# A change to a kernel

A Trainium2 kernel in Tile. Each change is traced through the code before it is run; then its result is given, and at the end why.

## The inputs

From the reference program:

~~~python
D_MODEL = 1024
BATCH = 1
SEQ = 1024
DEPTH = 1
MEM_LEN = 256
NORM_EPS = 1e-6
GDN_HEADS = 8
GDN_DK = 128
GDN_DV = 128
GDN_CONV = 4
GDN_CHUNK = 64
DIFF_HEADS = 8
DIFF_DH = 64
DIFF_Q_BLOCK = 128
MEM_HEADS = 4
MEM_DH = 256
N_BRANCH = 3
GDN_W = GDN_HEADS * GDN_DV
GDN_QKV_W = 2 * GDN_HEADS * GDN_DK + GDN_W
DIFF_W = DIFF_HEADS * 2 * DIFF_DH
MEM_W = MEM_HEADS * MEM_DH
IN_SPLITS = (GDN_QKV_W, GDN_HEADS, GDN_HEADS, GDN_W, DIFF_W, DIFF_W, DIFF_W, DIFF_W, MEM_W, MEM_W, N_BRANCH * D_MODEL)
IN_COLS = sum(IN_SPLITS)
kernel_name = "hybrid_gdn_diffattn_memxattn_gated_merge"
_drawn_inputs = setup_inputs
def setup_inputs(seed: int = 0) -> dict:
    key = jax.random.key(seed)
    ks = jax.random.split(key, 20)
    f32 = jnp.float32
    nrm = lambda k, shape, scale: jax.random.normal(k, shape, f32) * scale
    x = nrm(ks[0], (BATCH, SEQ, D_MODEL), 1.0)
    mem = nrm(ks[1], (BATCH, MEM_LEN, D_MODEL), 1.0)
    pre_norm_w = 1.0 + nrm(ks[2], (DEPTH, D_MODEL), 0.02)
    post_norm_w = 1.0 + nrm(ks[3], (DEPTH, D_MODEL), 0.02)
    w_in = nrm(ks[4], (DEPTH, D_MODEL, IN_COLS), D_MODEL ** -0.5)
    gdn_conv_w = nrm(ks[5], (DEPTH, GDN_CONV, GDN_QKV_W), GDN_CONV ** -0.5)
    gdn_a_log = jnp.log(jax.random.uniform(ks[6], (DEPTH, GDN_HEADS), f32, 1.0, 16.0))
    dt = jnp.exp(jax.random.uniform(ks[7], (DEPTH, GDN_HEADS), f32, math.log(1e-3), math.log(1e-1)))
    gdn_dt_bias = dt + jnp.log(-jnp.expm1(-dt))
    gdn_norm_w = 1.0 + nrm(ks[8], (DEPTH, GDN_DV), 0.02)
    diff_lambda = nrm(ks[9], (DEPTH, 4, DIFF_DH), 0.1)
    diff_norm_w = 1.0 + nrm(ks[10], (DEPTH, 2 * DIFF_DH), 0.02)
    mem_norm_w = 1.0 + nrm(ks[11], (DEPTH, D_MODEL), 0.02)
    w_mem_kv = nrm(ks[12], (DEPTH, D_MODEL, 2 * MEM_W), D_MODEL ** -0.5)
    w_br_gdn = nrm(ks[13], (DEPTH, GDN_W, D_MODEL), GDN_W ** -0.5)
    w_br_diff = nrm(ks[14], (DEPTH, DIFF_W, D_MODEL), DIFF_W ** -0.5)
    w_br_mem = nrm(ks[15], (DEPTH, MEM_W, D_MODEL), MEM_W ** -0.5)
    w_out = nrm(ks[16], (DEPTH, D_MODEL, D_MODEL), D_MODEL ** -0.5)
    return {"x": x, "mem": mem, "pre_norm_w": pre_norm_w, "post_norm_w": post_norm_w, "w_in": w_in, "gdn_conv_w": gdn_conv_w, "gdn_a_log": gdn_a_log, "gdn_dt_bias": gdn_dt_bias, "gdn_norm_w": gdn_norm_w, "diff_lambda": diff_lambda, "diff_norm_w": diff_norm_w, "mem_norm_w": mem_norm_w, "w_mem_kv": w_mem_kv, "w_br_gdn": w_br_gdn, "w_br_diff": w_br_diff, "w_br_mem": w_br_mem, "w_out": w_out}
def setup_inputs(seed=0):
    import zlib
    import numpy as np
    out = dict(_drawn_inputs(seed))
    spreads = {}
    factors = {'post_norm_w': 4.244,
     'gdn_norm_w': 4.863,
     'diff_lambda': 5.746,
     'diff_norm_w': 5.578,
     'mem_norm_w': 8.0}
    for name, (base, spread) in spreads.items():
        noise = np.random.default_rng([zlib.crc32(name.encode()), seed]).standard_normal(out[name].shape)
        drawn = base * np.exp(spread * noise) if base else spread * noise
        out[name] = __import__('jax').numpy.asarray(drawn.astype(out[name].dtype))
    for name, factor in factors.items():
        out[name] = (out[name] * factor).astype(out[name].dtype)
    return out
~~~

## The kernel

This version passes the check below.

~~~python
import math
from contextlib import ExitStack
import concourse.bass as bass
import concourse.tile as tile
from concourse import mybir
from concourse.masks import make_identity
from concourse._compat import with_exitstack
F32 = mybir.dt.float32
F32R = mybir.dt.float32r
AF = mybir.ActivationFunctionType
ALU = mybir.AluOpType
PSUM = bass.MemoryType.PSUM
DRAM = bass.MemoryType.DRAM
P = 128
S = 1024
D = 1024
KT = D // P
NT = S // P
H = 8
MEM = 256
EPS = 1e-6
NEG = -1.0e30
LAM_INIT = 0.8 - 0.6 * math.exp(-0.3 * 0)
C_QKV = 0
C_AB = 3072
C_Z = 3088
C_DQ = C_Z + 1024
C_DK = C_DQ + 1024
C_DV = C_DK + 1024
C_DZ = C_DV + 1024
C_MQ = C_DZ + 1024
C_MZ = C_MQ + 1024
C_G = C_MZ + 1024
def bc(ap, n):
    return ap.unsqueeze(2).to_broadcast([ap.shape[0], ap.shape[1], n])
def bm(ap, m):
    return ap.unsqueeze(1).to_broadcast([ap.shape[0], m, ap.shape[1]])
@with_exitstack
def hybrid_layer_kernel(
    ctx: ExitStack,
    tc: tile.TileContext,
    x, mem, pre_w, post_w, w_in, conv_w, a_log, dt_bias, gdn_w, lam_v, diff_w,
    mem_w, w_kv, w_bg, w_bd, w_bm, w_out, out,
):
    nc = tc.nc
    x, mem, w_in, conv_w, lam_v, w_kv, w_bg, w_bd, w_bm, w_out, out = (
        t[0] for t in (x, mem, w_in, conv_w, lam_v, w_kv, w_bg, w_bd, w_bm, w_out, out)
    )
    def pool(name, bufs=1, space=None):
        kw = {} if space is None else {"space": space}
        return tc.tile_pool(name=name, bufs=bufs, **kw)
    cp = ctx.enter_context(pool("const"))
    hp = ctx.enter_context(pool("hp"))
    yp = ctx.enter_context(pool("yp"))
    op = ctx.enter_context(pool("op"))
    wp = ctx.enter_context(pool("wp"))
    sm = ctx.enter_context(pool("sm"))
    dp = ctx.enter_context(pool("dp", space=DRAM))
    accp = ctx.enter_context(pool("accp", space=PSUM))
    sidp = ctx.enter_context(pool("sidp", space=PSUM))
    uid = [0]
    def nm(s):
        uid[0] += 1
        return f"{s}_{uid[0]}"
    def ot(shape=(P, 8, P), dt=F32):
        return op.tile(list(shape), dt, name=nm("o"), tag="o", bufs=8)
    def qt(shape=(P, S), dt=F32):
        return op.tile(list(shape), dt, name=nm("q"), tag="q", bufs=8)
    def ht():
        return hp.tile([P, D], F32R, name=nm("h"), tag="h", bufs=16)
    def yt(shape=(P, S), dt=F32):
        return yp.tile(list(shape), dt, name=nm("y"), tag="y", bufs=8)
    def acc():
        return accp.tile([P, S], F32, name=nm("acc"), tag="acc", bufs=2)
    def sd():
        return sidp.tile([P, 4, P], F32, name=nm("sd"), tag="sd", bufs=4)
    def small(shape, tag, bufs=2, dt=F32):
        return sm.tile(list(shape), dt, name=nm(tag), tag=tag, bufs=bufs)
    def cst(shape, name, dt=F32):
        return cp.tile(list(shape), dt, name=name, tag=name)
    V, A, G, T = nc.vector, nc.scalar, nc.gpsimd, nc.tensor
    ident = cst([P, P], "ident")
    make_identity(nc, ident)
    tri = cst([P, P], "tri")
    G.memset(tri, 1.0)
    G.affine_select(tri, tri, pattern=[[1, P]], compare_op=ALU.is_ge, fill=0.0, base=0, channel_multiplier=-1)
    mneg = cst([P, P], "mneg")
    G.memset(mneg, 0.0)
    G.affine_select(mneg, mneg, pattern=[[1, P]], compare_op=ALU.is_ge, fill=NEG, base=0, channel_multiplier=-1)
    ones = cst([P, P], "ones")
    G.memset(ones, 1.0)
    mhalf = cst([P, 8], "mhalf")
    G.memset(mhalf, -0.5)
    phalf = cst([P, 8], "phalf")
    G.memset(phalf, 0.5)
    NR = 96 + 8 + 8 + 1 + 1
    xts = [ot((P, D)) for _ in range(NT)]
    for t in range(3):
        nc.sync.dma_start(xts[t], x[t * P:(t + 1) * P, :])
    rows = yt([NR, P])
    nc.sync.dma_start(rows[0:96, :], conv_w.rearrange("j (t p) -> (j t) p", p=P))
    nc.sync.dma_start(rows[96:104, :], pre_w.rearrange("o (t p) -> (o t) p", p=P))
    nc.sync.dma_start(rows[104:112, :], mem_w.rearrange("o (t p) -> (o t) p", p=P))
    nc.sync.dma_start(rows[112:113, :], gdn_w)
    nc.sync.dma_start(rows[113:114, :], diff_w)
    for t in range(3, NT):
        nc.sync.dma_start(xts[t], x[t * P:(t + 1) * P, :])
    cols = cst([P, NR], "cols")
    pr = sd()
    T.transpose(pr[:, 0, :NR], rows, ident[:NR, :NR])
    V.tensor_copy(cols, pr[:, 0, :NR])
    prew = cols[:, 96:104]
    memw = cols[:, 104:112]
    gdnw = cols[:, 112:113]
    dfw = cst([P, 1], "dfw")
    V.tensor_scalar(dfw, cols[:, 113:114], 1.0 - LAM_INIT, None, op0=ALU.mult)
    def rpow(out_, in_, mul, add, half):
        t = small([P, 8], "rp", 4)
        n = in_.shape[-1]
        V.tensor_scalar(t[:, :n], in_, mul, add, op0=ALU.mult, op1=ALU.add)
        G.tensor_tensor(out_, t[:, :n], half[:, :n], op=ALU.pow)
    def wsplit(src):
        shape = list(src.shape)
        raw = wp.tile(shape, F32, name=nm("wr"), tag="wr", bufs=3)
        nc.sync.dma_start(raw, src)
        hi = wp.tile(shape, F32R, name=nm("wh"), tag="wh", bufs=2)
        A.copy(hi, raw)
        lo = wp.tile(shape, F32R, name=nm("wl"), tag="wl", bufs=2)
        V.tensor_tensor(lo, raw, hi.bitcast(F32), op=ALU.subtract)
        return hi, lo
    def wcols(w, j, col, ncol=P):
        return w[j * 512:(j + 1) * 512, col:col + ncol].rearrange("(k p) c -> p k c", p=P)
    threads = []
    def spawn(gen):
        threads.append(gen)
    def tick():
        for g in list(threads):
            if next(g, threads) is threads:
                threads.remove(g)
    def until(cond):
        while not cond():
            tick()
    def flush():
        until(lambda: not threads)
    def pause(n):
        for _ in range(n):
            yield
    def late(n, gen):
        yield from pause(n)
        yield from gen
    def gemm(w, col, hh, hl):
        ps = acc()
        for j in range(2):
            hi, lo = wsplit(wcols(w, j, col))
            for kk in range(4):
                k = 4 * j + kk
                for f in range(2):
                    sl = slice(f * 512, f * 512 + 512)
                    T.matmul(ps[:, sl], lhsT=hi[:, kk], rhs=hh[k][:, sl], start=(k == 0), stop=False)
                    T.matmul(ps[:, sl], lhsT=hi[:, kk], rhs=hl[k][:, sl], start=False, stop=False)
                for f in range(2):
                    sl = slice(f * 512, f * 512 + 512)
                    T.matmul(ps[:, sl], lhsT=lo[:, kk], rhs=hh[k][:, sl], start=False, stop=(k == 7))
                tick()
        return ps
    hh = [ht() for _ in range(KT)]
    hl = [ht() for _ in range(KT)]
    for g4 in range(2):
        xs = []
        for t4 in range(4):
            t = 4 * g4 + t4
            xt = xts[t]
            ss = small([P, 1], "ss", 4)
            A.activation(qt((P, D)), xt, AF.Square, accum_out=ss)
            rs = small([P, 1], "rs", 4)
            rpow(rs, ss, 1.0 / D, EPS, mhalf)
            V.tensor_scalar(xt, xt, rs, None, op0=ALU.mult)
            xs.append(xt)
        for k in range(KT):
            pt = sd()
            for t4 in range(4):
                T.transpose(pt[:, t4], xs[t4][:, k * P:(k + 1) * P], ident)
            sl = slice(g4 * 512, g4 * 512 + 512)
            pf = pt.rearrange("p a b -> p (a b)")
            A.activation(hh[k][:, sl], pf, AF.Copy, scale=prew[:, k:k + 1])
            V.scalar_tensor_tensor(hl[k][:, sl], pf, prew[:, k:k + 1], hh[k][:, sl].bitcast(F32),
                                   op0=ALU.mult, op1=ALU.subtract)
    os = {}
    def channels(n, o, wcol):
        res = qt()
        for b in range(2):
            pt = sd()
            for c4 in range(4):
                T.transpose(pt[:, c4], o[:, 4 * b + c4], ident)
            A.activation(res[:, b * 512:(b + 1) * 512], pt.rearrange("p a b -> p (a b)"), AF.Copy, scale=wcol)
            if b == 0:
                yield
        os[n] = res
    yscr = dp.tile([KT, P, S], F32, name="yscr")
    yh, yl = [], []
    gts = {}
    def zmul(n, zcol, tile_):
        pz = gemm(w_in, zcol + n * P, hh, hl)
        sz = tile_()
        A.activation(sz, pz, AF.Silu)
        until(lambda: n in os)
        V.tensor_tensor(os[n], os[n], sz, op=ALU.mult)
    def gate(bi, n):
        pg = gemm(w_in, C_G + bi * D + n * P, hh, hl)
        gt = xtile()
        A.activation(gt, pg, AF.Sigmoid)
        gts[n] = gt
    def branch(bi, w_b, ahead, beside=None):
        oh, ol = [], []
        for n in range(KT):
            o = os.pop(n)
            hi = yt(dt=F32R)
            A.copy(hi, o)
            lo = ot((P, S), F32R)
            V.tensor_tensor(lo, o, hi.bitcast(F32), op=ALU.subtract)
            oh.append(hi)
            ol.append(lo)
        for n in range(KT):
            if n == 4 and beside:
                spawn(beside())
            for m in range(n + ahead + 1):
                if m < KT and m >= n and m not in gts:
                    gate(bi, m)
            if bi:
                yp_ = xtile()
                nc.sync.dma_start(yp_, yscr[n])
            pb = gemm(w_b, n * P, oh, ol)
            t = gts.pop(n)
            V.tensor_tensor(t, pb, t, op=ALU.mult)
            if bi:
                G.tensor_tensor(t, t, yp_, op=ALU.add)
            if bi < 2:
                nc.sync.dma_start(yscr[n], t)
            else:
                new = (lambda: qt((P, S), F32R)) if n < 4 else ht
                hi, lo = new(), new()
                A.copy(hi, t)
                V.tensor_tensor(lo, t, hi.bitcast(F32), op=ALU.subtract)
                yh.append(hi)
                yl.append(lo)
    with ExitStack() as gx:
        gp = gx.enter_context(pool("gp"))
        def vtile(shape=(P, S), dt=F32):
            return gp.tile(list(shape), dt, name=nm("v"), tag="v", bufs=4)
        def et(shape=(P, 512), dt=F32):
            return gp.tile(list(shape), dt, name=nm("e"), tag="e", bufs=3)
        wab = et((P, KT, 2, 16), F32R)
        raw = et((P, KT, 16))
        nc.sync.dma_start(raw, w_in[:, C_AB:C_AB + 16].rearrange("(k p) c -> p k c", p=P))
        A.copy(wab[:, :, 0], raw)
        V.tensor_tensor(wab[:, :, 1], raw, wab[:, :, 0].bitcast(F32), op=ALU.subtract)
        pab = acc()
        for k in range(KT):
            for f in range(2):
                sl = slice(f * 512, f * 512 + 512)
                w2 = wab[:, k].rearrange("p a b -> p (a b)")
                T.matmul(pab[:32, sl], lhsT=w2, rhs=hh[k][:, sl], start=(k == 0), stop=False)
                T.matmul(pab[:32, sl], lhsT=w2, rhs=hl[k][:, sl], start=False, stop=(k == 7))
        ab = gp.tile([P, NT, 16], F32, name="ab")
        hdt = cst([P, 2, 8], "hdt")
        nc.sync.dma_start(hdt[:, 0], a_log.to_broadcast([P, 8]))
        nc.sync.dma_start(hdt[:, 1], dt_bias.to_broadcast([P, 8]))
        nea = cst([P, 8], "nea")
        def hc(name):
            return gp.tile([P, 8, NT], F32, name=name)
        beta, negG, negeG, eGl, eLG = (hc(n) for n in ("beta", "negG", "negeG", "eGl", "eLG"))
        gscr = dp.tile([64, P], F32, name="gscr")
        ready = set()
        def decays():
            abT = vtile((32, S))
            A.copy(abT, pab[:32])
            yield
            pt = sd()
            pv = pt.rearrange("p a b -> p (a b)")[:, :256].rearrange("p (c e) -> p c e", e=32)
            for c in range(NT):
                T.transpose(pv[:, c], abT[:, c * P:(c + 1) * P], ident[:32, :32])
            ab0 = et((P, NT, 16))
            A.copy(ab0, pv[:, :, 0:16])
            V.tensor_tensor(ab, pv[:, :, 16:32], ab0, op=ALU.add)
            A.activation(nea, hdt[:, 0], AF.Exp)
            V.tensor_scalar(nea, nea, -1.0, None, op0=ALU.mult)
            yield
            scratch = et((P, 6, 8, NT))
            gg, xa, e, s, u, acc_s = (scratch[:, n] for n in range(6))
            aT = ab[:, :, 0:8].rearrange("p c h -> p h c")
            bT = ab[:, :, 8:16].rearrange("p c h -> p h c")
            A.activation(beta, bT, AF.Exp, scale=-1.0)
            V.tensor_scalar(beta, beta, 1.0, None, op0=ALU.add)
            V.reciprocal(beta, beta)
            V.tensor_tensor(xa, aT, bc(hdt[:, 1], NT), op=ALU.add)
            V.tensor_scalar(e, xa, -1.0, None, op0=ALU.mult)
            V.tensor_tensor(e, e, xa, op=ALU.min)
            A.activation(e, e, AF.Exp)
            V.tensor_scalar(u, e, 2.0, None, op0=ALU.add)
            V.reciprocal(u, u)
            V.tensor_tensor(s, e, u, op=ALU.mult)
            V.tensor_tensor(u, s, s, op=ALU.mult)
            V.tensor_scalar(acc_s, u, 1.0 / 19, 1.0 / 17, op0=ALU.mult, op1=ALU.add)
            for n in (15, 13, 11, 9, 7, 5, 3, 1):
                V.tensor_tensor(acc_s, acc_s, u, op=ALU.mult)
                V.tensor_scalar(acc_s, acc_s, 1.0 / n, None, op0=ALU.add)
            V.tensor_tensor(acc_s, acc_s, s, op=ALU.mult)
            V.tensor_scalar(xa, xa, 0.0, None, op0=ALU.max)
            V.tensor_scalar(acc_s, acc_s, 2.0, None, op0=ALU.mult)
            V.tensor_tensor(xa, xa, acc_s, op=ALU.add)
            V.tensor_tensor(gg, xa, bc(nea, NT), op=ALU.mult)
            gflat = gg.rearrange("p h c -> p (h c)")
            yield from pause(4)
            pg = sd()
            T.matmul(pg[:, 0, :64], lhsT=tri, rhs=gflat, start=True, stop=True)
            T.matmul(pg[:, 1, :64], lhsT=ones, rhs=gflat, start=True, stop=True)
            T.matmul(pg[:64, 2, :], lhsT=gflat, rhs=tri, start=True, stop=True)
            f64 = lambda t: t.rearrange("p h c -> p (h c)")
            V.tensor_scalar(f64(negG), pg[:, 0, :64], -1.0, None, op0=ALU.mult)
            A.activation(f64(negeG), pg[:, 0, :64], AF.Exp)
            A.activation(f64(eGl), pg[:, 1, :64], AF.Exp)
            V.tensor_scalar(negeG, negeG, -1.0, None, op0=ALU.mult)
            V.tensor_tensor(f64(eLG), pg[:, 1, :64], f64(negG), op=ALU.add)
            A.activation(eLG, eLG, AF.Exp)
            gT = et((64, P))
            A.copy(gT, pg[:64, 2, :])
            nc.sync.dma_start(gscr, gT)
            ready.add("decays")
        spawn(decays())
        def conv_head(col, tile_):
            t = (col - C_QKV) // P
            ps = gemm(w_in, col, hh, hl)
            a = tile_((P, S))
            wj = lambda j: cols[:, j * 24 + t:j * 24 + t + 1]
            A.activation(a, ps, AF.Copy, scale=wj(3))
            for s_ in (1, 2, 3):
                V.scalar_tensor_tensor(a[:, s_:], ps[:, :S - s_], wj(3 - s_), a[:, s_:],
                                       op0=ALU.mult, op1=ALU.add)
            A.activation(a, a, AF.Silu)
            return a
        fj, nk = hc("fj"), hc("nk")
        lscr = [dp.tile([4, 4, 8, 32, 32], F32, name=nm("lscr")) for _ in range(2)]
        xscr = [dp.tile([2, 4, 4, 8, 32, 32], F32, name=nm("xscr")) for _ in range(2)]
        def transposed(src, b, ps):
            for c4 in range(4):
                c = 4 * b + c4
                T.transpose(ps[:, c4], src[:, c * P:(c + 1) * P], ident)
        def squares(src, ss):
            for b in range(2):
                ps = sd()
                transposed(src, b, ps)
                sq = et((P, 4, P))
                A.activation(sq, ps, AF.Square)
                V.tensor_reduce(ss[:, 4 * b:4 * b + 4], sq, axis=mybir.AxisListType.X, op=ALU.add)
                yield
        def decay(h, gm):
            nc.sync.dma_start(gm, gscr[8 * h:8 * h + 8, :].rearrange("c i -> (c i)").partition_broadcast(P))
            yield from pause(2)
            V.tensor_tensor(gm, gm, bm(mneg, 8), op=ALU.add)
            yield from pause(1)
            for c in range(8):
                A.activation(gm[:, c], gm[:, c], AF.Exp, bias=negG[:, h, c:c + 1])
        def chunk_products(b, dst, kT, rt, gm, diag=None):
            pl = sd()
            for c4 in range(4):
                cs = slice((4 * b + c4) * P, (4 * b + c4 + 1) * P)
                T.matmul(pl[:, c4], lhsT=kT[:, cs], rhs=rt[:, cs], start=True, stop=True)
            bs = slice(4 * b, 4 * b + 4)
            V.tensor_tensor(dst[:, bs], pl, gm[:, bs], op=ALU.mult)
            if diag is not None:
                tmp = et((P, 4, P))
                V.tensor_tensor(tmp, pl, bm(ident, 4), op=ALU.mult)
                V.tensor_reduce(diag[:, bs], tmp, axis=mybir.AxisListType.X, op=ALU.add)
        kT, LTs, XT, vs, qs = {}, {}, {}, {}, {}
        pre = {}
        def key(h):
            kT[h] = conv_head(C_QKV + 1024 + h * P, yt)
            spawn(key_side(h))
        def key_side(h):
            while "decays" not in ready:
                yield
            yield from pause(3)
            L = LTs[h] = ot()
            yield from decay(h, L)
            ssk = small([P, 8], "ssk")
            for b in range(2):
                chunk_products(b, L, kT[h], kT[h], L, ssk)
                yield
            V.tensor_scalar(fj[:, h], ssk, EPS, None, op0=ALU.add)
            V.reciprocal(fj[:, h], fj[:, h])
            V.tensor_tensor(fj[:, h], fj[:, h], beta[:, h], op=ALU.mult)
            G.tensor_tensor(L, L, bc(fj[:, h], P), op=ALU.mult)
            rpow(nk[:, h], ssk, 1.0, EPS, phalf)
            yield
            for b in range(4):
                sl = slice(32 * b, 32 * b + 32)
                nc.sync.dma_start(lscr[h // 4][b, h % 4].rearrange("c j i -> j c i"), L[sl, :, sl])
            ready.add(("key", h))
        def inverses(g):
            while not all(("key", 4 * g + h4) in ready for h4 in range(4)):
                yield
            nb = qt((P, 32, 32))
            xb = qt((P, 32, 32))
            yield
            nc.sync.dma_start(nb, lscr[g].rearrange("b h c j i -> (b h c) j i"))
            G.memset(xb, 0.0)
            G.memset(xb.rearrange("p i c -> p (i c)")[:, 0:1024:33], 1.0)
            tmp = yt((P, 256))
            yield from pause(2)
            for j in range(31):
                m, n = 31 - j, j + 1
                tv = tmp[:, :m * n].rearrange("p (i c) -> p i c", c=n)
                V.tensor_tensor(tv, bc(nb[:, j, j + 1:32], n), bm(xb[:, j, 0:n], m), op=ALU.mult)
                V.tensor_tensor(xb[:, j + 1:32, 0:n], xb[:, j + 1:32, 0:n], tv, op=ALU.subtract)
                if 5 < j < 26 or j % 2:
                    yield
            V.tensor_copy(nb.rearrange("p c i -> p i c"), xb)
            yield
            nc.sync.dma_start(xscr[g][0].rearrange("b h c j i -> (b h c) j i"), nb)
            nc.sync.dma_start(xscr[g][1].rearrange("b h c j i -> (b h c) j i"), xb)
            yield
            for h4 in (0, 2):
                yield from combine(g, h4)
        def combine(g, h4):
            hs = (4 * g + h4, 4 * g + h4 + 1)
            Xd = yt((P, 2, 8, 64))
            G.memset(Xd, 0.0)
            for n, h in enumerate(hs):
                XT[h] = qt((P, 8, P))
                G.memset(XT[h], 0.0)
            yield
            for n, h in enumerate(hs):
                for b in range(4):
                    sl = slice(32 * b, 32 * b + 32)
                    nc.sync.dma_start(XT[h][sl, :, sl], xscr[g][0, b, h4 + n].rearrange("c j i -> j c i"))
                    if b < 3:
                        cs = slice(32 * (b % 2), 32 * (b % 2) + 32)
                        nc.sync.dma_start(Xd[sl, n, :, cs], xscr[g][1, b, h4 + n].rearrange("c i j -> i c j"))
            yield from pause(3)
            full = lambda p_: p_.rearrange("p a b -> p (a b)")
            pair = lambda p_: full(p_).rearrange("p (n c i) -> p n c i", n=2, c=8)
            both = [(n, c, LTs[hs[n]], XT[hs[n]]) for n in range(2) for c in range(8)]
            W = et((P, 2, 8, 32))
            w0, w1 = pair(sd()), pair(sd())
            for n, c, L, X in both:
                T.matmul(w0[32:64, n, c], lhsT=L[0:32, c, 32:64], rhs=Xd[0:32, n, c, 0:32], start=True, stop=True)
                T.matmul(w1[96:128, n, c], lhsT=L[64:96, c, 96:128], rhs=Xd[64:96, n, c, 0:32], start=True, stop=True)
            V.tensor_copy(W[32:64], w0[32:64])
            A.copy(W[96:128], w1[96:128])
            yield
            x0, x1 = pair(sd()), pair(sd())
            for n, c, L, X in both:
                T.matmul(x0[0:32, n, c], lhsT=W[32:64, n, c], rhs=X[32:64, c, 32:64], start=True, stop=True)
                T.matmul(x0[32:64, n, c], lhsT=X[32:64, c, 32:64], rhs=W[32:64, n, c], start=True, stop=True)
                T.matmul(x1[64:96, n, c], lhsT=W[96:128, n, c], rhs=X[96:128, c, 96:128], start=True, stop=True)
            V.tensor_scalar(Xd[32:64, :, :, 0:32], x0[32:64], -1.0, None, op0=ALU.mult)
            for n, h in enumerate(hs):
                V.tensor_scalar(XT[h][0:32, :, 32:64], x0[0:32, n], -1.0, None, op0=ALU.mult)
                A.activation(XT[h][64:96, :, 96:128], x1[64:96, n], AF.Copy, scale=-1.0)
            yield
            W2 = yt((P, 2, 8, 64))
            half = lambda p_: full(p_).rearrange("p (c i) -> p c i", c=8)
            for n, h in enumerate(hs):
                p2 = half(sd())
                for c in range(8):
                    T.matmul(p2[64:128, c], lhsT=LTs[h][0:64, c, 64:128], rhs=Xd[0:64, n, c], start=True, stop=True)
                A.copy(W2[64:128, n], p2[64:128])
            yield
            for n, h in enumerate(hs):
                p3 = half(sd())
                for c in range(8):
                    T.matmul(p3[0:64, c], lhsT=W2[64:128, n, c], rhs=XT[h][64:128, c, 64:128], start=True, stop=True)
                V.tensor_scalar(XT[h][0:64, :, 64:128], p3[0:64], -1.0, None, op0=ALU.mult)
            yield
            ready.update(("inv", h) for h in hs)
        def val(h):
            vs[h] = conv_head(C_QKV + 2048 + h * P, vtile)
            spawn(val_side(h))
        def val_side(h):
            yield from pause(5)
            v3 = vs[h].rearrange("p (c d) -> p c d", d=P)
            for b in range(2):
                pv_ = sd()
                transposed(vs[h], b, pv_)
                bs = slice(4 * b, 4 * b + 4)
                V.tensor_tensor(v3[:, bs], pv_, bc(nk[:, h, bs], P), op=ALU.mult)
                yield
            vs[h] = v3
            ready.add(("val", h))
        def qry(h):
            qs[h] = conv_head(C_QKV + h * P, ot)
            spawn(qry_side(h))
        def qry_side(h):
            AT = ot()
            yield from decay(h, AT)
            ssq = small([P, 8], "ssq", 4)
            yield from squares(qs[h], ssq)
            eg = [et() for _ in range(2)]
            for f in range(2):
                nc.sync.dma_start(eg[f], gscr[8 * h + 4 * f:8 * h + 4 * f + 4, :].rearrange("c i -> (c i)").partition_broadcast(P))
            yield from pause(2)
            for b in range(2):
                chunk_products(b, AT, kT[h], qs[h], AT)
                A.activation(eg[b], eg[b], AF.Exp)
                yield
            for f in range(2):
                sl = slice(f * 512, f * 512 + 512)
                G.tensor_tensor(qs[h][:, sl], qs[h][:, sl], eg[f], op=ALU.mult)
            pre[h] = (AT, ssq)
            yield
            ready.add(("qry", h))
        def scan(h0):
            hs = (h0, h0 + 1)
            while not all((w, h) in ready for w in ("val", "qry", "inv") for h in hs):
                yield
            sso = {h: small([P, 8], "sso", 4) for h in hs}
            St = {}
            for c in range(8):
                cs = slice(c * P, (c + 1) * P)
                kd, So = {}, dict(St)
                pa = sd()
                for n, h in enumerate(hs):
                    if c:
                        T.matmul(pa[:, n], lhsT=kT[h][:, cs], rhs=So[h], start=True, stop=True)
                for n, h in enumerate(hs):
                    if c < 7:
                        T.transpose(pa[:, 2 + n], kT[h][:, cs], ident)
                for n, h in enumerate(hs):
                    if c:
                        V.scalar_tensor_tensor(vs[h][:, c], pa[:, n], negeG[:, h, c:c + 1], vs[h][:, c],
                                               op0=ALU.mult, op1=ALU.add)
                    if c < 7:
                        kd[h] = small([P, P], "kd", 2)
                        A.activation(kd[h], pa[:, 2 + n], AF.Copy, scale=eLG[:, h, c:c + 1])
                yield
                py = sd()
                for n, h in enumerate(hs):
                    T.matmul(py[:, n], lhsT=XT[h][:, c], rhs=vs[h][:, c], start=True, stop=True)
                yv = small([P, 2, P], "yv", 2)
                for n, h in enumerate(hs):
                    V.tensor_scalar(yv[:, n], py[:, n], fj[:, h, c:c + 1], None, op0=ALU.mult)
                yield
                if c < 7:
                    for n, h in enumerate(hs):
                        T.matmul(py[:, 2 + n], lhsT=kd[h], rhs=yv[:, n], start=True, stop=True)
                po = sd()
                for n, h in enumerate(hs):
                    if c:
                        T.matmul(po[:, n], lhsT=qs[h][:, cs], rhs=So[h], start=True, stop=False)
                    T.matmul(po[:, n], lhsT=pre[h][0][:, c], rhs=yv[:, n], start=(c == 0), stop=True)
                for n, h in enumerate(hs):
                    if c < 7:
                        St[h] = small([P, P], f"St{n}", 2)
                        if c:
                            V.scalar_tensor_tensor(St[h], So[h], eGl[:, h, c:c + 1], py[:, 2 + n],
                                                   op0=ALU.mult, op1=ALU.add)
                        else:
                            V.tensor_copy(St[h], py[:, 2 + n])
                for n, h in enumerate(hs):
                    A.copy(vs[h][:, c], po[:, n])
                    A.activation(po[:, n], po[:, n], AF.Square, accum_out=sso[h][:, c:c + 1])
                yield
            for h in hs:
                ssq = pre[h][1]
                V.tensor_scalar(ssq, ssq, P * EPS, P * EPS * EPS, op0=ALU.mult, op1=ALU.add)
                V.scalar_tensor_tensor(sso[h], sso[h], 1.0 / P, ssq, op0=ALU.mult, op1=ALU.add)
                G.tensor_tensor(sso[h], sso[h], mhalf, op=ALU.pow)
                G.tensor_tensor(vs[h], vs[h], bc(sso[h], P), op=ALU.mult)
                spawn(late(4, channels(h, vs[h], gdnw)))
        def scans():
            for h0 in range(0, H, 2):
                yield from scan(h0)
        def blocks():
            for g in range(2):
                yield from inverses(g)
        spawn(blocks())
        spawn(scans())
        for h in range(4):
            key(h)
        for h0 in (0, 2):
            for step in (val, qry):
                step(h0)
                step(h0 + 1)
        for h in range(4, 8):
            key(h)
        for h0 in (4, 6):
            for step in (val, qry):
                step(h0)
                step(h0 + 1)
        for n in range(6):
            zmul(n, C_Z, yt)
        flush()
    xp = ctx.enter_context(pool("xp"))
    def xtile():
        return xp.tile([P, S], F32, name=nm("x"), tag="x", bufs=6)
    for n in range(6, KT):
        zmul(n, C_Z, xtile)
    gate(0, 0)
    branch(0, w_bg, 1)
    base = xtile()
    ii = xp.tile([P, S], mybir.dt.int32, name="ii", tag="x", bufs=6)
    G.iota(ii, pattern=[[1, S]], base=-896, channel_multiplier=-1)
    G.tensor_copy(base, ii)
    G.tensor_scalar(base, base, 8.0, None, op0=ALU.mult)
    G.affine_select(base, base, pattern=[[-1, S]], compare_op=ALU.is_ge, fill=NEG, base=896, channel_multiplier=1)
    lv = xp.tile([P, 4, 64], F32, name="lv", tag="x", bufs=6)
    nc.sync.dma_start(lv, lam_v.rearrange("a b -> (a b)").partition_broadcast(P))
    pr2 = xp.tile([P, 2, 64], F32, name="pr2", tag="x", bufs=6)
    V.tensor_tensor(pr2[:, 0], lv[:, 0], lv[:, 1], op=ALU.mult)
    V.tensor_tensor(pr2[:, 1], lv[:, 2], lv[:, 3], op=ALU.mult)
    l2 = small([P, 2], "l2", 1)
    V.tensor_reduce(l2, pr2, axis=mybir.AxisListType.X, op=ALU.add)
    A.activation(l2, l2, AF.Exp)
    nlam = cst([P, 1], "nlam")
    V.tensor_tensor(nlam, l2[:, 1:2], l2[:, 0:1], op=ALU.subtract)
    V.tensor_scalar(nlam, nlam, LAM_INIT, None, op0=ALU.subtract)
    def copy_head(col):
        ps = gemm(w_in, col, hh, hl)
        a = xtile()
        A.copy(a, ps)
        return a
    LO, HI = slice(0, 64), slice(64, 128)
    def split_k(col):
        ps = gemm(w_in, col, hh, hl)
        res = []
        for a, b in ((LO, HI), (HI, LO)):
            t = yt(dt=F32R)
            A.copy(t[a], ps[a])
            V.tensor_tensor(t[b], ps[a], t[a].bitcast(F32), op=ALU.subtract)
            res.append(t)
        return res
    def split_q(col, h):
        ps = gemm(w_in, col, hh, hl)
        f = 2.0 ** (h + 1)
        res = []
        ql = xp.tile([P, S], F32R, name=nm("ql"), tag="x", bufs=6)
        for a, b in ((LO, HI), (HI, LO)):
            t = yt(dt=F32R)
            A.activation(t[a], ps[a], AF.Copy, scale=f)
            A.activation(t[b], ps[a], AF.Copy, scale=f)
            V.scalar_tensor_tensor(ql[a], ps[a], f, t[a].bitcast(F32), op0=ALU.mult, op1=ALU.subtract)
            res.append(t)
        return res, ql
    def diff_side(h, q2, ql, k2, vT):
        l0 = small([P, 8], "l0")
        sso = small([P, 8], "dso")
        scl = 0.125 * 2.0 ** -(h + 1)
        s, mxs = {}, {}
        def scores(i, m):
            w = (i + 1) * P
            off = 896 - i * P
            if m == 0:
                mxs[i] = small([P, 2, 2], "mx", 4)
                if w <= 512:
                    both = ot((P, 2, 512))
                    s[i] = [both[:, 0], both[:, 1]]
                else:
                    s[i] = [ot((P, S)), ot((P, S))]
            st, mx = s[i][m], mxs[i]
            r = (LO, HI)[m]
            cuts = (0, 384, w) if w == 640 else (0, w) if w <= 512 else (0, 512, w)
            for j, (u, e) in enumerate(zip(cuts, cuts[1:])):
                ps = sd().rearrange("p a b -> p (a b)")
                T.matmul(ps[:, :e - u], lhsT=q2[m][:, i * P:(i + 1) * P], rhs=k2[m][:, u:e],
                         start=True, stop=False)
                T.matmul(ps[:, :e - u], lhsT=ql[r, i * P:(i + 1) * P], rhs=k2[m][r, u:e],
                         start=False, stop=True)
                V.tensor_tensor_reduce(st[:, u:e], ps[:, :e - u], base[:, off + u:off + e], 1.0,
                                       NEG if u == 0 else mx[:, 0, m:m + 1], op0=ALU.add, op1=ALU.max,
                                       accum_out=mx[:, j, m:m + 1])
            return w > 512
        def weights(i):
            w = (i + 1) * P
            s0, s1 = s[i]
            ng = small([P, 2], "ng", 4)
            V.tensor_scalar(ng, mxs[i][:, (w - 1) // 512], -scl, None, op0=ALU.mult)
            l1 = small([P, 1], "l1", 4)
            A.activation(s0[:, :w], s0[:, :w], AF.Exp, bias=ng[:, 0:1], scale=scl, accum_out=l0[:, i:i + 1])
            A.activation(s1[:, :w], s1[:, :w], AF.Exp, bias=ng[:, 1:2], scale=scl, accum_out=l1)
            c1 = small([P, 1], "c1", 4)
            V.reciprocal(c1, l1)
            V.scalar_tensor_tensor(c1, c1, l0[:, i:i + 1], nlam, op0=ALU.mult, op1=ALU.mult)
            V.scalar_tensor_tensor(s0[:, :w], s1[:, :w], c1, s0[:, :w], op0=ALU.mult, op1=ALU.add)
        def tokens(vt, b):
            pvv = sd()
            for c4 in range(4):
                c = 4 * b + c4
                T.transpose(pvv[:, c4], vT[:, c * P:(c + 1) * P], ident)
            A.copy(vt[:, 4 * b:4 * b + 4], pvv)
        def turn(i, b):
            pT = s[i][1].rearrange("p (a b) -> p a b", b=P)
            n = min(4, i + 1 - b)
            pp = sd()
            for c4 in range(n):
                T.transpose(pp[:, c4], s[i][0][:, (b + c4) * P:(b + c4 + 1) * P], ident)
            if b == 0:
                A.copy(pT[:, b:b + n], pp[:, :n])
            else:
                V.tensor_copy(pT[:, b:b + n], pp[:, :n])
        def values(i):
            pT = s[i][1].rearrange("p (a b) -> p a b", b=P)
            po = sd()
            for c in range(i + 1):
                T.matmul(po[:, 0], lhsT=pT[:, c], rhs=vt[:, c], start=(c == 0), stop=(c == i))
            A.copy(o[:, i], po[:, 0])
            A.activation(po[:, 0], po[:, 0], AF.Square, accum_out=sso[:, i:i + 1])
        while h and ("diff", h - 1) not in ready:
            yield
        for i in range(NT + 2):
            if i < NT:
                if scores(i, 0):
                    yield
                scores(i, 1)
                weights(i)
                if i:
                    yield
            if i == 1:
                vt = ot()
                tokens(vt, 0)
                tokens(vt, 1)
                o = ot()
            if 1 <= i <= NT:
                turn(i - 1, 0)
                yield
                if i > 4:
                    turn(i - 1, 4)
                    yield
            if i >= 2:
                values(i - 2)
                if i < NT + 1:
                    yield
        V.tensor_tensor(l0, l0, l0, op=ALU.mult)
        V.tensor_scalar(l0, l0, EPS, None, op0=ALU.mult)
        V.scalar_tensor_tensor(sso, sso, 1.0 / P, l0, op0=ALU.mult, op1=ALU.add)
        G.tensor_tensor(sso, sso, mhalf, op=ALU.pow)
        G.tensor_tensor(o, o, bc(sso, P), op=ALU.mult)
        ready.add(("diff", h))
        yield from pause(5)
        yield from channels(h, o, dfw)
    mh, ml = [], []
    def mem_norm():
        mts = []
        for t in range(2):
            mt = qt((P, D))
            nc.sync.dma_start(mt, mem[t * P:(t + 1) * P, :])
            mts.append(mt)
        for _ in range(2):
            mh.append(qt((P, 4, MEM), F32R))
            ml.append(qt((P, 4, MEM), F32R))
        yield from pause(4)
        sq = qt((P, D))
        for mt in mts:
            ss = small([P, 1], "ss", 4)
            A.activation(sq, mt, AF.Square, accum_out=ss)
            rs = small([P, 1], "rs", 4)
            rpow(rs, ss, 1.0 / D, EPS, mhalf)
            yield
            V.tensor_scalar(mt, mt, rs, None, op0=ALU.mult)
            yield
        for k2 in range(4):
            pt = sd()
            for kk in range(2):
                for t in range(2):
                    T.transpose(pt[:, 2 * kk + t], mts[t][:, (2 * k2 + kk) * P:(2 * k2 + kk + 1) * P], ident)
            for kk in range(2):
                k = 2 * k2 + kk
                src = pt[:, 2 * kk:2 * kk + 2].rearrange("p a b -> p (a b)")
                A.activation(mh[k // 4][:, k % 4], src, AF.Copy, scale=memw[:, k:k + 1])
                V.scalar_tensor_tensor(ml[k // 4][:, k % 4], src, memw[:, k:k + 1],
                                       mh[k // 4][:, k % 4].bitcast(F32), op0=ALU.mult, op1=ALU.subtract)
            yield
    for h in range(H):
        k2 = split_k(C_DK + h * P)
        q2, ql = split_q(C_DQ + h * P, h)
        if h >= 2:
            zmul(h - 2, C_DZ, xtile)
        vT = copy_head(C_DV + h * P)
        spawn(diff_side(h, q2, ql, k2, vT))
    zmul(H - 2, C_DZ, xtile)
    for n in range(3):
        gate(1, n)
    zmul(H - 1, C_DZ, xtile)
    branch(1, w_bd, 1, mem_norm)
    mk = [[ot((P, 4, MEM), F32R) for _ in range(2)] for _ in range(2)]
    flush()
    for n in range(KT):
        pm = acc()
        for j in range(2):
            hi, lo = wsplit(wcols(w_kv, j, n * P))
            for kk in range(4):
                T.matmul(pm[:, :MEM], lhsT=hi[:, kk], rhs=mh[j][:, kk], start=(j + kk == 0), stop=False)
                T.matmul(pm[:, :MEM], lhsT=hi[:, kk], rhs=ml[j][:, kk], start=False, stop=False)
                T.matmul(pm[:, :MEM], lhsT=lo[:, kk], rhs=mh[j][:, kk], start=False, stop=(j == 1 and kk == 3))
        hi, lo = (t[:, n % 4] for t in mk[n // 4])
        A.copy(hi, pm[:, :MEM])
        V.tensor_tensor(lo, pm[:, :MEM], hi.bitcast(F32), op=ALU.subtract)
    mv = [[ot((P, D), F32R) for _ in range(2)] for _ in range(2)]
    for f in range(2):
        pm = acc()
        for k in range(KT):
            hi, lo = wsplit(w_kv[k * P:(k + 1) * P, D + f * 512:D + (f + 1) * 512])
            for t in range(2):
                ts_ = slice(t * P, (t + 1) * P)
                T.matmul(pm[:, t * 512:(t + 1) * 512], lhsT=mh[k // 4][:, k % 4, ts_], rhs=hi, start=(k == 0), stop=False)
                T.matmul(pm[:, t * 512:(t + 1) * 512], lhsT=mh[k // 4][:, k % 4, ts_], rhs=lo, start=False, stop=False)
                T.matmul(pm[:, t * 512:(t + 1) * 512], lhsT=ml[k // 4][:, k % 4, ts_], rhs=hi, start=False, stop=(k == 7))
        for t in range(2):
            hi, lo = (m[:, f * 512:(f + 1) * 512] for m in mv[t])
            A.copy(hi, pm[:, t * 512:(t + 1) * 512])
            V.tensor_tensor(lo, pm[:, t * 512:(t + 1) * 512], hi.bitcast(F32), op=ALU.subtract)
    def split_head(col):
        ps = gemm(w_in, col, hh, hl)
        hi, lo = yt(dt=F32R), yt(dt=F32R)
        A.copy(hi, ps)
        V.tensor_tensor(lo, ps, hi.bitcast(F32), op=ALU.subtract)
        return hi, lo
    PASSES = ((0, 0), (0, 1), (1, 0))
    def mem_side(h, q2):
        while h and ("mem", h - 1) not in ready:
            yield
        pT = [[yt(dt=F32R) for _ in range(2)] for _ in range(2)]
        pms = {}
        def scores(i2):
            ps = sd().rearrange("p (a b) c -> p a (b c)", a=2)
            for a in range(2):
                i = 2 * i2 + a
                for d in range(2):
                    n = 2 * h + d
                    for u, v in PASSES:
                        T.matmul(ps[:, a], lhsT=q2[d][u][:, i * P:(i + 1) * P], rhs=mk[n // 4][v][:, n % 4],
                                 start=(d + u + v == 0), stop=(d + u == 2))
            mx = small([P, 2], "mmx", 4)
            V.tensor_reduce(mx, ps, axis=mybir.AxisListType.X, op=ALU.max)
            V.tensor_scalar(mx, mx, -1.0 / 16, None, op0=ALU.mult)
            pm = pms[i2] = xp.tile([P, 2, MEM], F32, name=nm("pm"), tag="x", bufs=6)
            lm = small([P, 2], "lm", 4)
            for a in range(2):
                A.activation(pm[:, a], ps[:, a], AF.Exp, bias=mx[:, a:a + 1], scale=1.0 / 16,
                             accum_out=lm[:, a:a + 1])
            V.reciprocal(lm, lm)
            G.tensor_tensor(pm, pm, bc(lm, MEM), op=ALU.mult)
        def turn(i2):
            pp = sd()
            for mt in range(2):
                for a in range(2):
                    T.transpose(pp[:, 2 * mt + a], pms[i2][:, a, mt * P:(mt + 1) * P], ident)
            for mt in range(2):
                src = pp[:, 2 * mt:2 * mt + 2].rearrange("p a b -> p (a b)")
                hi, lo = (t[:, i2 * 256:(i2 + 1) * 256] for t in pT[mt])
                A.copy(hi, src)
                V.tensor_tensor(lo, src, hi.bitcast(F32), op=ALU.subtract)
        yield from pause(2)
        for i2 in range(6):
            if i2 < 4:
                scores(i2)
                yield
            if i2 >= 2:
                turn(i2 - 2)
                yield
        for d in range(2):
            r = qt()
            cs = slice(h * 256 + d * P, h * 256 + (d + 1) * P)
            for f in range(2):
                sl = slice(f * 512, f * 512 + 512)
                po = sd().rearrange("p a b -> p (a b)")
                for mt in range(2):
                    for u, v in PASSES:
                        T.matmul(po, lhsT=mv[mt][u][:, cs], rhs=pT[mt][v][:, sl],
                                 start=(mt + u + v == 0), stop=(mt + u == 2))
                A.copy(r[:, sl], po)
                yield
            os[2 * h + d] = r
        ready.add(("mem", h))
    wh, wl = [], []
    def out_half(k, f):
        sl = slice(f * 512, f * 512 + 512)
        raw = wp.tile([P, 512], F32, name=nm("wr"), tag="wr", bufs=3)
        nc.sync.dma_start(raw, w_out[k * P:(k + 1) * P, sl])
        A.copy(wh[k][:, sl], raw)
        V.tensor_tensor(wl[k][:, sl], raw, wh[k][:, sl].bitcast(F32), op=ALU.subtract)
    def out_weights():
        for k in range(4):
            wh.append(ht())
            wl.append(ht())
            for f in range(2):
                out_half(k, f)
                yield from pause(2)
    for h in range(4):
        spawn(mem_side(h, [split_head(C_MQ + h * 256 + d * P) for d in range(2)]))
        if h:
            for n in (2 * h - 2, 2 * h - 1):
                zmul(n, C_MZ, xtile)
    for n in range(2):
        gate(2, n)
    for n in (6, 7):
        zmul(n, C_MZ, xtile)
    branch(2, w_bm, 3, out_weights)
    flush()
    for k in range(4, KT):
        wh.append(yt(dt=F32R))
        wl.append(ot((P, D), F32R))
        for f in range(2):
            out_half(k, f)
    pw = xtile()
    nc.sync.dma_start(pw, post_w.to_broadcast([P, D]))
    def finish(t, po):
        ts_ = slice(t * P, (t + 1) * P)
        xr = xtile()
        nc.sync.dma_start(xr, x[ts_, :])
        res = xtile()
        rs = small([P, 1], "frs", 2)
        A.activation(res, po, AF.Square, accum_out=rs)
        rpow(rs, rs, 1.0 / D, EPS, mhalf)
        V.scalar_tensor_tensor(res, po, rs, pw, op0=ALU.mult, op1=ALU.mult)
        G.tensor_tensor(res, res, xr, op=ALU.add)
        nc.sync.dma_start(out[ts_, :], res)
    def products(po, t, ks):
        ts_ = slice(t * P, (t + 1) * P)
        for k in ks:
            for lt, rt in ((yh, wh), (yh, wl), (yl, wh)):
                for f in range(2):
                    T.matmul(po[:, f * 512:(f + 1) * 512], lhsT=lt[k][:, ts_], rhs=rt[k][:, f * 512:(f + 1) * 512],
                             start=(k == 0 and lt is yh and rt is wh), stop=(k == 7 and lt is yl))
    pos = [acc(), acc()]
    for t in range(2):
        products(pos[t], t, range(4))
    for t in range(2):
        products(pos[t], t, range(4, KT))
        finish(t, pos[t])
    for t in range(2, NT):
        po = acc()
        products(po, t, range(KT))
        finish(t, po)
_INS = ["x", "mem", "pre_norm_w", "post_norm_w", "w_in", "gdn_conv_w", "gdn_a_log", "gdn_dt_bias", "gdn_norm_w",
        "diff_lambda", "diff_norm_w", "mem_norm_w", "w_mem_kv", "w_br_gdn", "w_br_diff", "w_br_mem", "w_out"]
_OUT = (1, 1024, 1024)
def kernel(**inputs):
    import numpy as _np
    import concourse.bacc as _bacc
    from concourse.bass_utils import run_bass_kernel_spmd as _run
    nc = _bacc.Bacc("TRN2", target_bir_lowering=False, num_devices=1)
    arrays, args = {}, []
    for name in _INS:
        a = _np.ascontiguousarray(inputs[name])
        arrays[f"in_{name}_dram"] = a
        args.append(nc.dram_tensor(f"in_{name}_dram", a.shape, mybir.dt.from_np(a.dtype), kind="ExternalInput").ap())
    args.append(nc.dram_tensor("out_0_dram", _OUT, F32, kind="ExternalOutput").ap())
    with tile.TileContext(nc) as tc:
        hybrid_layer_kernel(tc, *args)
    r = _run(nc, [arrays], core_ids=[0])
    return r.results[0]["out_0_dram"]
~~~

## The check

Each version is built for the chip and then run in the instruction-level simulator with its race detector on. The run must end, and the outputs must be finite and agree with the reference within bounds. A version can fail by a data race, a semaphore race, a deadlock, NaN or inf, wrong values, a read of memory that it has not written, or a refusal by the build. The simulator fills memory that was never written with NaN and refuses most reads of bytes that still belong to an earlier tile. Tile gives a tile its slot at its first write; tiles of one tag take their slots in the order in which the code first writes them, while other ready work may be reordered; a deadlock over slots is found when the kernel is built. The race detector takes semaphore waits and drains, with what follows from them, as order. Queue order serves between TensorE's matmuls and transposes, except in the row-tile case below; on another engine it does not order a compute instruction's write after an earlier compute instruction's read, whatever the distance. It also counts as data races, when nothing orders them, two engines on one PSUM bank and 32-partition quadrant, reads included; two matmuls from different row tiles of one tiling mode into one bank and quadrant; and two Pool instructions in which different Q7 cores both read or both write the same 16 partitions, the cores being counted from each operand's start partition. A wait on an engine's compute instruction covers its earlier compute instructions. Most reads of SBUF or PSUM bytes last written under another tensor's name are refused, padding included.

## Change 1, to the kernel above

~~~diff
--- before.py
+++ after.py
@@ -89,6 +89,10 @@
     G.affine_select(mneg, mneg, pattern=[[1, P]], compare_op=ALU.is_ge, fill=NEG, base=0, channel_multiplier=-1)
     ones = cst([P, P], "ones")
     G.memset(ones, 1.0)
+    blk = cst([P, 4, 32], "blk")
+    G.memset(blk, 1.0)
+    G.affine_select(blk, blk, pattern=[[-32, 4], [0, 32]], compare_op=ALU.is_ge, fill=0.0, base=0, channel_multiplier=1)
+    G.affine_select(blk, blk, pattern=[[32, 4], [0, 32]], compare_op=ALU.is_ge, fill=0.0, base=31, channel_multiplier=-1)
     mhalf = cst([P, 8], "mhalf")
     G.memset(mhalf, -0.5)
     phalf = cst([P, 8], "phalf")
@@ -368,9 +372,10 @@
             bs = slice(4 * b, 4 * b + 4)
             V.tensor_tensor(dst[:, bs], pl, gm[:, bs], op=ALU.mult)
             if diag is not None:
-                tmp = et((P, 4, P))
-                V.tensor_tensor(tmp, pl, bm(ident, 4), op=ALU.mult)
-                V.tensor_reduce(diag[:, bs], tmp, axis=mybir.AxisListType.X, op=ALU.add)
+                for c4 in range(4):
+                    c = 4 * b + c4
+                    V.tensor_tensor_reduce(pl[:, c4], pl[:, c4], ident, 1.0, 0.0, op0=ALU.mult, op1=ALU.add,
+                                           accum_out=diag[:, c:c + 1])
         kT, LTs, XT, vs, qs = {}, {}, {}, {}, {}
         pre = {}
         def key(h):
@@ -436,29 +441,44 @@
                     if b < 3:
                         cs = slice(32 * (b % 2), 32 * (b % 2) + 32)
                         nc.sync.dma_start(Xd[sl, n, :, cs], xscr[g][1, b, h4 + n].rearrange("c i j -> i c j"))
+            WX = et((P, 2, 2, 4, 32))
+            Wd, Xs = WX[:, 0], WX[:, 1]
+            for n in range(2):
+                for p_ in range(2):
+                    nc.sync.dma_start(Xs[:, n, 2 * p_:2 * p_ + 2],
+                                      xscr[g][0, 2 * p_ + 1, h4 + n].rearrange("(q a) j i -> (a j) q i", a=4))
             yield from pause(3)
             full = lambda p_: p_.rearrange("p a b -> p (a b)")
-            pair = lambda p_: full(p_).rearrange("p (n c i) -> p n c i", n=2, c=8)
-            both = [(n, c, LTs[hs[n]], XT[hs[n]]) for n in range(2) for c in range(8)]
-            W = et((P, 2, 8, 32))
-            w0, w1 = pair(sd()), pair(sd())
-            for n, c, L, X in both:
-                T.matmul(w0[32:64, n, c], lhsT=L[0:32, c, 32:64], rhs=Xd[0:32, n, c, 0:32], start=True, stop=True)
-                T.matmul(w1[96:128, n, c], lhsT=L[64:96, c, 96:128], rhs=Xd[64:96, n, c, 0:32], start=True, stop=True)
-            V.tensor_copy(W[32:64], w0[32:64])
-            A.copy(W[96:128], w1[96:128])
-            yield
-            x0, x1 = pair(sd()), pair(sd())
-            for n, c, L, X in both:
-                T.matmul(x0[0:32, n, c], lhsT=W[32:64, n, c], rhs=X[32:64, c, 32:64], start=True, stop=True)
-                T.matmul(x0[32:64, n, c], lhsT=X[32:64, c, 32:64], rhs=W[32:64, n, c], start=True, stop=True)
-                T.matmul(x1[64:96, n, c], lhsT=W[96:128, n, c], rhs=X[96:128, c, 96:128], start=True, stop=True)
+            XB = yt((P, 8, 4, 32))
+            V.tensor_tensor(XB, Xs.rearrange("p n g i -> p (n g) i").unsqueeze(2).to_broadcast([P, 8, 4, 32]),
+                            bm(blk.rearrange("p a i -> p (a i)"), 8).rearrange("p m (a i) -> p m a i", a=4), op=ALU.mult)
+            Wb = et((P, 2, 2, P))
+            pq = [(p_, q) for p_ in range(2) for q in range(2)]
+            for n, h in enumerate(hs):
+                w = sd()
+                for p_, q in pq:
+                    ks, c4 = slice(64 * p_, 64 * p_ + 32), slice(4 * q, 4 * q + 4)
+                    T.matmul(w[:, 2 * p_ + q], lhsT=LTs[h][ks, c4, 64 * p_ + 32:64 * p_ + 64], rhs=Xd[ks, n, c4, 0:32],
+                             start=True, stop=True)
+                V.tensor_tensor(Wb[:, n], w[:, 0:2], bm(blk.rearrange("p a i -> p (a i)"), 2), op=ALU.mult)
+                for a in range(4):
+                    sl = slice(32 * a, 32 * a + 32)
+                    A.copy(Wd[sl, n], w[sl, :, sl])
+                yield
+            x0 = full(sd()).rearrange("p (n c i) -> p n c i", n=2, c=8)
+            for n in range(2):
+                for p_, q in pq:
+                    c4, m = slice(4 * q, 4 * q + 4), 2 * p_ + q
+                    if p_ == 0:
+                        T.matmul(x0[32:64, n, c4], lhsT=Xs[:, n, m], rhs=Wb[:, n, q], start=True, stop=True)
+                    T.matmul(x0[64 * p_:64 * p_ + 32, n, c4], lhsT=Wd[:, n, m],
+                             rhs=XB[:, 4 * n + m].rearrange("p a i -> p (a i)"), start=True, stop=True)
             V.tensor_scalar(Xd[32:64, :, :, 0:32], x0[32:64], -1.0, None, op0=ALU.mult)
             for n, h in enumerate(hs):
                 V.tensor_scalar(XT[h][0:32, :, 32:64], x0[0:32, n], -1.0, None, op0=ALU.mult)
-                A.activation(XT[h][64:96, :, 96:128], x1[64:96, n], AF.Copy, scale=-1.0)
-            yield
-            W2 = yt((P, 2, 8, 64))
+                A.activation(XT[h][64:96, :, 96:128], x0[64:96, n], AF.Copy, scale=-1.0)
+            yield
+            W2 = XB.rearrange("p g a i -> p (g a i)").rearrange("p (n c i) -> p n c i", n=2, c=8)
             half = lambda p_: full(p_).rearrange("p (c i) -> p c i", c=8)
             for n, h in enumerate(hs):
                 p2 = half(sd())
~~~

### Trace

1. The diff, hunk by hunk.
 - Hunk 1 adds constant `blk` [128, 4, 32], made by one `G.memset` and two `affine_select`.
 - Hunk 2 is in `chunk_products`. The `et` scratch and `tensor_reduce` go, and four `tensor_tensor_reduce` per half write back into the PSUM tile `pl` with `accum_out` in `diag`.
 - Hunk 3 is in `combine`.
   - `WX` (tag e) holds `Wd` and `Xs`, and four DMAs fill `Xs`.
   - `XB` (tag y) and `Wb` (tag e) are new.
   - The 32-row matmuls that wrote `w0` and `w1` become four wide matmuls per head into one `w` (tag sd).
   - `x0` now takes all second products and `x1` is gone.
   - `W2` becomes a view of `XB`.
   - One more yield is taken.

2. Is `blk` the intended mask? The first select keeps p - 32a >= 0. The second keeps 31 - p + 32a >= 0. At p=0 only a=0 stays; at p=70 only a=2 (70-64=6, 31-6=25); at p=127 only a=3. So `blk` is 1 exactly where p//32 == a. The memset writes every element first.

3. Is the diagonal reduction legal and complete? `pl` is PSUM and `ident` is SBUF, so there is one PSUM tensor input, and the output is fp32 in PSUM. For b=0, c runs 0..3; for b=1, 4..7; all eight columns of `ssk` are written before `fj` reads them. The earlier `V.tensor_tensor(dst[:, bs], pl, gm[:, bs]...)` has read `pl` before it is overwritten, and the overlap in the tile gives a tracked dependency. Each column starts at 0.0 and sums one nonzero term. This closes.

4. Does `Xs` hold the right blocks? The source `xscr[g][0, 2 * p_ + 1, h4 + n]` is [8, 32, 32], with c = 4q + a. Partition 32a + j has DRAM step 32 throughout, since a steps 1024 = 32*32. So `Xs[32a+j, n, 2p+q, i]` is the transposed inverse block 1 or 3 of chunk 4q+a. All 128 partitions, both n and all four m are written. The DRAM read after the `xscr` write is on a tracked tile.

5. Is `XB` right? It has 8*4*32 = 1024 floats, the y slot's 4 KiB. Its operands have three free dims: steps (32, 0, 1) and (0, 32, 1). `XB[p, g, a, i]` is `Xs` where p//32 == a, else 0, a block-diagonal operand of K=128. Both inputs start at partition 0, so the quadrant warning for two SBUF inputs does not bite.

6. The wide first products, by hand, for n=0:
 - (p_,q) = (0,0): `ks` = 0:32, `c4` = 0:4, lhsT is [32, 4*32] so M=128, rhs N=128, output `w[:, 0]`.
 - (0,1): `ks` = 0:32, output `w[:, 1]`.
 - (1,0): `ks` = 64:96, output `w[:, 2]`.
 - (1,1): `ks` = 64:96, output `w[:, 3]`.
 Values: `w[32a+i', m, 32a'+i]` is useful on a = a', which both the mask and the `w[sl, :, sl]` copies pick. The arithmetic is what the old `w0` and `w1` gave.

7. What do these four share in PSUM? `sd()` is `[P, 4, P]` fp32, 4*128*4 = 2048 bytes per partition, exactly one bank. All four outputs span partitions 0..127, so all four quadrants of that one bank are written. The operands of (0,1) start at SBUF partition 0 with K=32, which is row tile 0. The operands of (1,0) start at partition 64 with K=32, which is row tile 64. Both have M=128, so they are the same tiling mode. The Trainium skill's PSUM page says different row tiles may not access one bank at the same time and that software must synchronise them; it records error 1004, or silently wrong sums, for one bank and quadrant.

8. Does anything put a wait between (0,1) and (1,0)? Their columns are disjoint (128:256 against 256:384), neither reads the other's result, and both are TensorE instructions, so only queue order stands between them. The check exempts row tiles from queue order. Inputs of (1,0), `LTs[h]` and `Xd[64:96]`, come from DMAs and GpSimd, Vector or Scalar writes, none of which follows matmul (0,1). The readers of `w` come after all four. The removed code put rows 0:32 into `w0` and rows 64:96 into `w1`, separate `sd` tiles and thus separate banks. That separation is gone, and nothing printed replaces it. The TensorE page also describes such tiles as running concurrently, about 4 ns apart. The suspicion holds: an unordered same-bank, same-quadrant pair, repeated for each head.

9. Remaining places: `x0`. Its matmuls use K=128 (`Xs`, `Wd`, `Wb` and `XB` over all partitions), so there is one row tile, with outputs at 32:64, 0:32 and 64:96. `x0[32:64]` = `Xs` transposed times masked W, giving the a' block of each chunk; `Wd` times `XB` gives the transposed form. No row tile conflict. `Wd` is written on all four quadrants for m 0..3.

10. `w` is read by Vector (`Wb`) and Scalar (`Wd`) in one bank. Those are two engines on one tile in one bank, which Tile serialises. `W2` as a view of `XB` overwrites partitions 64:128 after the `x0` matmuls read `XB`; this is a tracked dependency under one name.

11. Slots. `WX` is held until `x0`, and `Wb` is needed for that, so tag e (3 slots) can have `WX` plus two `eg`. `Wb` then waits for an `eg`, whose release needs `chunk_products` and a GpSimd multiply but no further e tile (`diag` is None there). No cycle. Tag y still takes two tiles per `combine`. `blk` adds 512 bytes per partition.

12. Operand forms: out `w[:, m]` is [128, 128] while rhs is [32, 4, 32]. Element counts agree, 128 each; whether the builder insists on equal shapes is not shown, so a small chance of a refusal remains.

13. Weighing: the row tile pair in step 8 is present, since Tile adds no wait of its own between the two matmuls. The values would otherwise agree. The builder's shape rule is the only thing that could come earlier, and nothing printed shows it. The forecast is a data race on the bank of `w`, between the row 0 and row 64 matmuls.

Verdict before the run: it fails with a data race (chance of passing: 5 in 100).

### Result

The version was refused by the build.

~~~text
AssertionError: matmul: the stationary operand (lhsT) lowers to [[1024, 32], [128, 4], [1, 32]], which must be a [K, M] pattern with exactly one free dimension (got 3 dims including the partition dim); slice or rearrange lhsT so its free dims merge (the compiler back end: "RHS AP can only have one free dimension")
  line 142, in tick: if next(g, threads) is threads:
  line 595, in blocks: yield from inverses(g)
  line 428, in inverses: yield from combine(g, h4)
  line 461, in combine: T.matmul(w[:, 2 * p_ + q], lhsT=LTs[h][ks, c4, 64 * p_ + 32:64 * p_ + 64], rhs=Xd[ks, n, c4, 0:32],
~~~

## Trying a fix

The stationary operand `LTs[h][ks, c4, ...]` takes 32 columns from each of four chunks. Chunks lie 128 elements apart, so `[128, 4]` and `[1, 32]` cannot merge; a merge needs a chunk step of 32. The new wide first product brought this in; the removed code took one chunk. `Xs[:, n, m]` and `Wd[:, n, m]` have one free dimension. The repair here packs each head's eight blocks in each row tile. `Wb[:, n]` holds 256 elements, exactly 8*32, and gets its masked values only after these products, so it needs no new slot. The refusal hid the bank conflict of step 8, so each row tile also gets its own `sd` tile. Moving operands and outputs whose shapes differ, the doubt of step 12, are given equal shapes in both product groups.

~~~diff
--- before.py
+++ after.py
@@ -456,13 +456,18 @@
             pq = [(p_, q) for p_ in range(2) for q in range(2)]
             for n, h in enumerate(hs):
-                w = sd()
+                w = [sd() for _ in range(2)]
+                for p_ in range(2):
+                    ks = slice(64 * p_, 64 * p_ + 32)
+                    V.tensor_copy(Wb[ks, n].rearrange("p q (a i) -> p (q a) i", a=4),
+                                  LTs[h][ks, :, 64 * p_ + 32:64 * p_ + 64])
                 for p_, q in pq:
                     ks, c4 = slice(64 * p_, 64 * p_ + 32), slice(4 * q, 4 * q + 4)
-                    T.matmul(w[:, 2 * p_ + q], lhsT=LTs[h][ks, c4, 64 * p_ + 32:64 * p_ + 64], rhs=Xd[ks, n, c4, 0:32],
+                    T.matmul(w[p_][:, q].rearrange("p (a i) -> p a i", a=4), lhsT=Wb[ks, n, q], rhs=Xd[ks, n, c4, 0:32],
                              start=True, stop=True)
-                V.tensor_tensor(Wb[:, n], w[:, 0:2], bm(blk.rearrange("p a i -> p (a i)"), 2), op=ALU.mult)
+                V.tensor_tensor(Wb[:, n], w[0][:, 0:2], bm(blk.rearrange("p a i -> p (a i)"), 2), op=ALU.mult)
                 for a in range(4):
                     sl = slice(32 * a, 32 * a + 32)
-                    A.copy(Wd[sl, n], w[sl, :, sl])
+                    for p_ in range(2):
+                        A.copy(Wd[sl, n, 2 * p_:2 * p_ + 2], w[p_][sl, 0:2, sl])
                 yield
             x0 = full(sd()).rearrange("p (n c i) -> p n c i", n=2, c=8)
@@ -471,7 +476,8 @@
                     c4, m = slice(4 * q, 4 * q + 4), 2 * p_ + q
                     if p_ == 0:
-                        T.matmul(x0[32:64, n, c4], lhsT=Xs[:, n, m], rhs=Wb[:, n, q], start=True, stop=True)
+                        T.matmul(x0[32:64, n, c4], lhsT=Xs[:, n, m],
+                                 rhs=Wb[:, n, q].rearrange("p (a i) -> p a i", a=4), start=True, stop=True)
                     T.matmul(x0[64 * p_:64 * p_ + 32, n, c4], lhsT=Wd[:, n, m],
-                             rhs=XB[:, 4 * n + m].rearrange("p a i -> p (a i)"), start=True, stop=True)
+                             rhs=XB[:, 4 * n + m], start=True, stop=True)
             V.tensor_scalar(Xd[32:64, :, :, 0:32], x0[32:64], -1.0, None, op0=ALU.mult)
             for n, h in enumerate(hs):
~~~

`Wb[ks, n, q]` is a contiguous [32, 128] operand, and its overwrite is a tracked write after the four matmuls. Each bank now has one row tile. Tag e keeps its two tiles per `combine`; two of four sd slots are taken per head, and their readers need no later sd tile. What remains is a builder rule for the strided moving operand `Xd[ks, n, c4, 0:32]`, or an order of slots between `combine` and `scan` that was miscounted. Chance of passing: 77 in 100.

The patched version was refused by the build.

~~~text
ValueError: Not enough space for pool "gp" with 24.25 kb per partition, max_allocated=0 in MemoryType.SB. There was 24 kb per partition left
  Pool allocated at kernel.py:251
  line 975, in kernel: hybrid_layer_kernel(tc, *args)
~~~

### A second try, on top of the first

The run shows no refusal at the matmuls, so the first cause is cured; a space fault that it hid now shows. Pool `gp` needs 24.25 kb: four v tiles of 4, three e tiles of 2, `ab` of 0.5 and seven `hc` tiles of 0.25. The message leaves 24, so 0.25 is short. The change added one constant, `blk` [P, 4, 32], of 4*32*4 = 512 bytes in the const pool; step 11 counted it but compared no total. Without it 24.5 would be left. The repair must give back at least 256 bytes. All 32 columns of a block in `blk` are equal, so [P, 4] holds the mask: 16 bytes, or 32 with padding, which frees 480. Its readers, `XB` and `Wb`, broadcast it over the columns. Fewer slots for v or e would touch the tile order.

~~~diff
--- before.py
+++ after.py
@@ -90,8 +90,8 @@
     ones = cst([P, P], "ones")
     G.memset(ones, 1.0)
-    blk = cst([P, 4, 32], "blk")
+    blk = cst([P, 4], "blk")
     G.memset(blk, 1.0)
-    G.affine_select(blk, blk, pattern=[[-32, 4], [0, 32]], compare_op=ALU.is_ge, fill=0.0, base=0, channel_multiplier=1)
-    G.affine_select(blk, blk, pattern=[[32, 4], [0, 32]], compare_op=ALU.is_ge, fill=0.0, base=31, channel_multiplier=-1)
+    G.affine_select(blk, blk, pattern=[[-32, 4]], compare_op=ALU.is_ge, fill=0.0, base=0, channel_multiplier=1)
+    G.affine_select(blk, blk, pattern=[[32, 4]], compare_op=ALU.is_ge, fill=0.0, base=31, channel_multiplier=-1)
     mhalf = cst([P, 8], "mhalf")
     G.memset(mhalf, -0.5)
@@ -452,5 +452,5 @@
             XB = yt((P, 8, 4, 32))
             V.tensor_tensor(XB, Xs.rearrange("p n g i -> p (n g) i").unsqueeze(2).to_broadcast([P, 8, 4, 32]),
-                            bm(blk.rearrange("p a i -> p (a i)"), 8).rearrange("p m (a i) -> p m a i", a=4), op=ALU.mult)
+                            bc(blk, 32).unsqueeze(1).to_broadcast([P, 8, 4, 32]), op=ALU.mult)
             Wb = et((P, 2, 2, P))
             pq = [(p_, q) for p_ in range(2) for q in range(2)]
@@ -465,5 +465,7 @@
                     T.matmul(w[p_][:, q].rearrange("p (a i) -> p a i", a=4), lhsT=Wb[ks, n, q], rhs=Xd[ks, n, c4, 0:32],
                              start=True, stop=True)
-                V.tensor_tensor(Wb[:, n], w[0][:, 0:2], bm(blk.rearrange("p a i -> p (a i)"), 2), op=ALU.mult)
+                V.tensor_tensor(Wb[:, n].rearrange("p q (a i) -> p q a i", a=4),
+                                w[0][:, 0:2].rearrange("p q (a i) -> p q a i", a=4),
+                                bc(blk, 32).unsqueeze(1).to_broadcast([P, 2, 4, 32]), op=ALU.mult)
                 for a in range(4):
                     sl = slice(32 * a, 32 * a + 32)
~~~

The const pool shrinks by 480 bytes, so about 24.47 kb is left for the 24.25 kb of `gp`; `xp` later needs six tiles of 4 kb, 24 in all. The mask keeps its values and has three free dims, with steps 0, 1, 0. The risks are a rule against a step of 0 in two dims, and whatever the schedule or the simulator shows, since neither may have been reached: a slot order, or a bank shared by the two engines reading `w`. Chance of passing: 80 in 100.

The patched version passed the check.

The run confirms that the packed `lhsT`, the two `sd()` tiles per head and the narrow `blk` build and pass together; no run tested one of them alone, and the patched version was not run on a chip. The patch cures the fault and the space shortage behind it. It keeps the wide products, and gives up the direct read of `LTs[h]` for two packing copies per head, and the single bank for `w`.

## Why change 1 failed

The deciding rule comes from the first message: the stationary operand must be a [K, M] pattern with exactly one free dimension. The removed lines met it with one chunk per matmul. The moving operand `Xd[ks, n, c4, 0:32]` keeps its two free dims in the patched version, so the limit concerns `lhsT`.

The second refusal has its own rule: what the pools hold per partition must fit in SBUF together, and the constants stay allocated beside `gp`. Before the change 0.25 kb was to spare.

On a chip. The build refuses this version, so no program exists and nothing reaches a chip.

The trace in hindsight. Step 6 went wrong. It says "lhsT is [32, 4*32] so M=128", which counts elements and assumes that the four 32-column pieces form one dimension. Step 12 returned to operand forms but compared only the output with `rhs`. Writing the step of `c4` beside the run of 32 would have shown a gap of 96 elements. Step 13 therefore ranked the race first and called the builder's shape rule, the doubt of step 12, the only thing that could come earlier; the form of `lhsT` and the space shortage could too. Step 11 gave the size of `blk` but added up no pool, so it missed the shortage.

The race named in steps 7 and 8 agrees with the check's text and the Trainium skill's page on PSUM: row tiles 0 and 64 write one bank and the same quadrants. No run shows it, since the version with one `w` per head never got past the build. The patched version does not have it: `w = [sd() for _ in range(2)]` gives each row tile its own bank.

To carry over. When a change batches several small matmuls into one wide one, write the stationary operand as [step, count] pairs and check that its free dims merge into one; a matching element count does not show this. When it adds a constant, add up the pools that are live beside it.
